# A change to a kernel

A Trainium2 kernel in raw Bass. Each change is traced through the code before it is run; then its result is given, and at the end why.

## The inputs

From the reference program:

~~~python
D_MODEL = 1024
BATCH = 1
SEQ = 1024
DEPTH = 1
MEM_LEN = 256
ROPE_THETA = 10000.0
MAX_POS_OFFSET = 1024
RET_HEADS = 4
RET_DK = 64
RET_DV = 64
RET_CHUNK = 128
RET_W = RET_HEADS * RET_DV
SGU_GROUPS = 4
SGU_DIM = 64
SGU_CHUNK = 128
SGU_W = SGU_GROUPS * SGU_DIM
MLA_HEADS = 8
MLA_Q_RANK = 256
MLA_KV_RANK = 128
MLA_NOPE = 64
MLA_ROPE = 32
MLA_V = 64
MLA_W = MLA_HEADS * MLA_V
ATTN_BLOCK = 128
D_MIX = RET_W + SGU_W + MLA_W
IN_COLS = 4 * RET_W + 2 * SGU_W + MLA_Q_RANK + MLA_KV_RANK + MLA_ROPE
XA_HEADS = 4
XA_DIM = 128
XA_W = XA_HEADS * XA_DIM
N_EXPERTS = 16
N_GROUPS = 4
EXPERTS_PER_GROUP = N_EXPERTS // N_GROUPS
TOP_K = 2
D_EXPERT = 256
DEEPNORM_ALPHA = (2 * DEPTH) ** 0.25
DEEPNORM_BETA = (8 * DEPTH) ** -0.25
LN_EPS = 1e-5
kernel_name = 'hybrid_retention_sgu_mla_moe'
~~~

The reference program's inputs, by name, type and shape:

~~~text
x: float32 [1, 1024, 1024]
mem: float32 [1, 256, 1024]
positions: int32 [1, 1024]
w_in: float32 [1, 1024, 1952]
w_out: float32 [1, 1024, 1024]
sgu_ln_g: float32 [1, 256]
sgu_ln_b: float32 [1, 256]
sgu_w: float32 [1, 4, 128, 128]
sgu_b: float32 [1, 4, 128]
mla_q_norm_g: float32 [1, 256]
mla_w_uq: float32 [1, 256, 768]
mla_kv_norm_g: float32 [1, 128]
mla_w_ukv: float32 [1, 128, 1024]
xa_wq: float32 [1, 1024, 512]
xa_wk: float32 [1, 1024, 512]
xa_wv: float32 [1, 1024, 512]
xa_wo: float32 [1, 512, 1024]
ln_mix_g: float32 [1, 1024]
ln_mix_b: float32 [1, 1024]
ln_xa_g: float32 [1, 1024]
ln_xa_b: float32 [1, 1024]
ln_moe_g: float32 [1, 1024]
ln_moe_b: float32 [1, 1024]
router_w: float32 [1024, 16]
router_bias: float32 [16]
expert_w_gate: float32 [1, 16, 1024, 256]
expert_w_up: float32 [1, 16, 1024, 256]
expert_w_down: float32 [1, 16, 256, 1024]
~~~

## The kernel

This version passes the check below. Parts that the changes do not touch are left out, as marked.

~~~python
import math
import concourse.bass as bass
import numpy as np
from concourse import mybir
f32 = mybir.dt.float32
f32r = mybir.dt.float32r
i32 = mybir.dt.int32
bf16 = mybir.dt.bfloat16
ACT = mybir.ActivationFunctionType
ALU = mybir.AluOpType
AX = mybir.AxisListType
P = 128
S, D = 1024, 1024
NT = S // P
KD = D // P
MEM = 256
RH, RD = 4, 64
# ... lines 18 to 26 left out
NE, NG, EG, DE = 16, 4, 4, 256
# ... lines 28 to 33 stand in the diff
MLA_SCALE = MQ ** -0.5
# ... lines 35 to 40 left out
C_ID, C_MASK, C_DEC, C_QDEC, C_INNER, C_ST, C_FREQ, C_TRI = 0, 128, 256, 768, 1024, 1280, 1282, 1346
# ... lines 42 to 44 left out
def constants():
# ... lines 46 to 50 left out
    for h in range(RH):
# ... lines 52 to 55 left out
        rows = slice(RD * (h % 2), RD * (h % 2) + RD)
# ... lines 57 to 66 left out
    def at(name, kib, shape, dt=f32):
        return nc.alloc_sbuf_tensor_at(name, shape, dt, offset=SBUF_BASE + int(kib * 1024))
    return at
def over(ap, shape):
    return ap.broadcast_to(shape)
def project(nc, k):
    at, A = k.at, k.dram
# ... lines 74 to 88 left out
    mv = at("mv", 205.625, [P, 2])
    rs = at("rs", 205.75, [P, 2])
    halfs = at("halfs", 205.875, [P, 2])
    junk = at("junk", 205.9375, [P, 256])
# ... lines 93 to 112 left out
    with nc.psum_tensor("unit_ps", [P, 4, 512], f32) as ps, \
# ... lines 114 to 219 left out
            def link(ins):
                chain[0] += 1
                ins.then_inc(dve_chain, 1)
                dve.wait_ge(dve_chain, chain[0])
# ... lines 224 to 310 left out
            def link(ins):
                chain[0] += 1
                ins.then_inc(pool_chain, 1)
                pool.wait_ge(pool_chain, chain[0])
# ... lines 315 to 327 left out
def prepare(nc, k):
    at, A, cst = k.at, k.dram, k.cst
# ... lines 330 to 345 left out
    ident = cst[:, C_ID:C_ID + P]
# ... lines 347 to 374 left out
    with nc.psum_tensor("banks2", [P, 8, 512], f32) as ps, \
# ... lines 376 to 480 left out
        def _(dve):
            chain = [0]
            def link(ins):
                chain[0] += 1
                ins.then_inc(dve_chain, 1)
                dve.wait_ge(dve_chain, chain[0])
            dve.memset(state[:], 0.0).then_inc(state_zeroed, 1)
            for t in range(NT):
# ... lines 489 to 525 left out
                for h in range(RH):
                    r = slice(RD * (h % 2), RD * (h % 2) + RD)
                    blk = ps[r, 6, (h // 2) * P + RD * (h % 2):(h // 2) * P + RD * (h % 2) + RD]
                    st = state[r, h // 2, r]
# ... lines 530 to 542 left out
            def link(ins):
                chain[0] += 1
                ins.then_inc(pool_chain, 1)
                pool.wait_ge(pool_chain, chain[0])
# ... lines 547 to 557 left out
def attend(nc, k):
    at, A, cst = k.at, k.dram, k.cst
    prob = at("prob", 12, [P, 2, 2, 4 * P])
    probT = at("prob_T", 20, [P, 2, 2, 4 * P])
# ... lines 562 to 569 stand in the diff
    max_ready = k.sem("max_ready")
# ... lines 571 to 576 left out
    dve_chain, zeroed = k.sem("chain3"), k.sem("zeroed")
    with nc.psum_tensor("s_ps", [P, 2, 2, 512], f32) as sps, \
            nc.psum_tensor("t_ps", [P, 2, 512], f32) as tps, \
            nc.psum_tensor("o_ps", [P, 2, 512], f32) as ops, \
            nc.Block() as block:
        @block.sync
# ... lines 583 to 593 stand in the diff
        @block.tensor
# ... lines 595 to 654 left out
        def _(dve):
            chain = [0]
            def link(ins):
                chain[0] += 1
                ins.then_inc(dve_chain, 1)
                dve.wait_ge(dve_chain, chain[0])
# ... lines 661 to 666 left out
            for u in range(len(units) + 1):
# ... lines 668 to 679 left out
                if u >= 1:
# ... lines 681 to 685 left out
                    dve.tensor_copy(probT[:, v % 2, 0, 0:(z - a) * P], tps[:, 0, 0:(z - a) * P]).then_inc(pT_copied, 1)
                    if units[v][0] and v == units.index((units[v][0], 0)) + 1:
                        take(units[v][0] - 1)
            take(NT - 1)
# ... lines 690 to 696 stand in the diff
    mlo = at("mixT_lo", 20, [P, 2, KD, P], f32r)
    wraw = k.w_out_raw
    whi = at("wo_hi", 105, [P, KD, D], f32r)
    wlo = at("wo_lo", 137, [P, KD, D], f32r)
    g = at("ln1_g", 62, [P, D])
    b = at("ln1_b", 66, [P, D])
    st = at("ln1_st", 201.5, [P, 2, 6])
    mv = at("ln1_mv", 201.625, [P, 2, 2])
    rs = at("ln1_rs", 201.75, [P, 2])
    half = at("ln1_half", 201.875, [P, 1])
    ident = cst[:, C_ID:C_ID + P]
    x1 = k.x1
    tmp = at("ln1_tmp", 202, [P, D])
# ... lines 710 to 713 left out
    loaded = k.sem("x_gains_loaded")
    w_hi, w_lo = k.sem("wo_hi_done"), k.sem("wo_lo_done")
    mix_t, m_hi, m_lo = k.sem("mix_t"), k.sem("mix_hi"), k.sem("mix_lo")
    summed, taken = k.sem("mix_summed"), k.sem("mix_taken")
    var_ready, rstd_ready = k.sem("ln1_var"), k.sem("ln1_rstd")
    dve_chain, pool_chain = k.sem("chain4"), k.sem("pool_chain4")
    with nc.psum_tensor("mixT_ps", [P, 2, 2, 512], f32) as tps, \
            nc.psum_tensor("mix_acc", [P, 2, 2, 512], f32) as acc, \
            nc.Block() as block:
# ... lines 723 to 729 stand in the diff
            for s in range(KD):
# ... lines 731 to 737 left out
        def _(pe):
# ... lines 739 to 747 left out
            for t in range(NT):
# ... lines 749 to 753 left out
                for s in range(KD):
                    if t == 0:
                        pe.wait_ge(w_lo, s + 1)
                    hi, lo = mhi[:, t % 2, s, :], mlo[:, t % 2, s, :]
# ... lines 758 to 787 left out
        def _(dve):
            chain = [0]
            def link(ins):
                chain[0] += 1
                ins.then_inc(dve_chain, 1)
                dve.wait_ge(dve_chain, chain[0])
            def rest(t):
                dve.wait_ge(m_hi, t + 1)
                dve.tensor_tensor(mlo[:, t % 2].rearrange("p s c -> p (s c)"), tps[:, t % 2].rearrange("p j c -> p (j c)"),
# ... lines 797 to 804 stand in the diff
                dve.tensor_tensor(wlo[:, s, :], wraw[:, s, :], whi[:, s, :].bitcast(f32), ALU.subtract).then_inc(w_lo, 1)
            dve.wait_ge(loaded, 160)
            for t in range(NT):
# ... lines 808 to 814 stand in the diff
                    last = dve.bn_stats(st[:, j, :], x1[:, t, 512 * j:512 * j + 512])
                link(last)
                dve.bn_aggr(mv[:, t % 2, :], st[:].rearrange("p j c -> p (j c)")).then_inc(var_ready, 1)
# ... lines 818 to 829 left out
            def link(ins):
                chain[0] += 1
                ins.then_inc(pool_chain, 1)
                pool.wait_ge(pool_chain, chain[0])
# ... lines 834 to 838 left out
def cross_attend(nc, k):
    at, A, cst = k.at, k.dram, k.cst
# ... lines 841 to 851 left out
    rw = at("router_w", 70, [P, KD, NE])
    tmp = at("ln2_tmp", 81, [P, D])
    rawo = at("xwo_raw", 89, [P, XH, D])
    v_sum, v_taken = k.sem("xv_sum"), k.sem("xv_taken")
    o_loaded, w_hi, w_lo = k.sem("xwo_loaded"), k.sem("xwo_hi_done"), k.sem("xwo_lo_done")
    rw_loaded, x2_t, x2_copied, logit = (k.sem(n) for n in ("rw_loaded", "x2_t", "x2_copied", "logit"))
    st = at("ln2_st", 201.5, [P, 2, 6])
    mv = at("ln2_mv", 201.625, [P, 2, 2])
    rs = at("ln2_rs", 201.75, [P, 2])
    half = at("ln2_half", 201.875, [P, 1])
    nmx = at("xneg_max", 202, [P, XH])
    rsum = at("xrow_sum", 202.0625, [P, XH])
    rinv = at("xrow_inv", 202.125, [P, XH])
    rb = at("router_bias", 24, [P, NE])
# ... lines 866 to 873 left out
    gate = at("gate", 27.75, [P, NT, NE])
    fits = at("fits", 28.25, [P, NT, NE])
    val = at("slot_val", 28.75, [P, NT, NE])
    beats = at("beats", 50, [P, EG, NT * NG, EG])
    gbeats = at("group_beats", 52, [P, NG, NT, NG])
    gsum = at("group_sum", 52.5, [P, NT, NG])
    best = at("best_group", 52.625, [P, NT, NG])
    sel_b = at("selected_b", 52.75, [P, NT, NE], bf16)
    over_cap = at("over_cap", 53, [P, NT, NE])
    den = at("gate_den", 53.5, [P, NT])
# ... lines 884 to 895 stand in the diff
    loaded = k.sem("gains6_loaded")
# ... lines 897 to 901 left out
    summed, taken = k.sem("xsummed"), k.sem("xtaken")
    var_ready, rstd_ready = k.sem("ln2_var"), k.sem("ln2_rstd")
    x2_made = k.sem("x2_made")
    dve_chain, pool_chain = k.sem("chain6"), k.sem("pool_chain6")
    flat = "p j c -> p (j c)"
    BATCHES = [(0, 4), (4, 6), (6, 8)]
    with nc.psum_tensor("x_tps", [P, 2, 512], f32) as tps, nc.psum_tensor("x_qps", [P, 512], f32) as qps, \
            nc.psum_tensor("x_sps", [P, 2, 512], f32) as sps, nc.psum_tensor("x_ops", [P, 512], f32) as ops, \
            nc.psum_tensor("x_acc", [P, 2, 512], f32) as acc, nc.Block(no_gpsimd_drain=True) as block:
# ... lines 911 to 1111 left out
        def _(dve):
            chain = [0]
            def link(ins):
                chain[0] += 1
                ins.then_inc(dve_chain, 1)
                dve.wait_ge(dve_chain, chain[0])
            def x_rest(t):
                dve.wait_ge(x_hi, t + 1)
                dve.tensor_tensor(xlo[:].rearrange(flat), tps[:].rearrange(flat), xhi[:].rearrange(flat).bitcast(f32), ALU.subtract)\
# ... lines 1121 to 1127 stand in the diff
                link(last)
                dve.bn_aggr(mv[:, t % 2, :], st[:].rearrange(flat)).then_inc(var_ready, 1)
            def norm(t):
# ... lines 1131 to 1138 stand in the diff
                for j in range(4):
                    if j < 3:
                        last = dve.tensor_tensor(b[:, j, :, j + 1:4], over(v[:, :, j:j + 1], [P, n, 3 - j]), v[:, :, j + 1:4], ALU.is_ge)
                    if j:
                        last = dve.tensor_tensor(b[:, j, :, 0:j], over(v[:, :, j:j + 1], [P, n, j]), v[:, :, 0:j], ALU.is_gt)
                link(last)
                link(dve.tensor_reduce(out, b.rearrange("p j n i -> p n i j"), AX.X, ALU.add))
            def rank_experts(n):
                lo, hi = BATCHES[n]
# ... lines 1148 to 1159 left out
            def choose(n):
                lo, hi = BATCHES[n]
# ... lines 1162 to 1164 left out
                link(dve.tensor_tensor(sel[:, t, :].rearrange("p t (g e) -> p (t g) e", e=EG), rank[:, t].rearrange("p t g e -> p (t g) e"),
                                       over(best[:, t, :].rearrange("p t g -> p (t g)")[:, :, None], [P, NG * (hi - lo), EG]), ALU.mult))
                dve.tensor_copy(sel_b[:, t, :], sel[:, t, :]).then_inc(chosen, 1)
                link(dve.tensor_tensor(gate[:, t, :], sel[:, t, :], score[:, t, :], ALU.mult))
# ... lines 1169 to 1176 stand in the diff
                dve.wait_ge(placed, n + 1)
                at_row = sps[:, n % 2, 0:NE * (hi - lo)].rearrange("p (t e) -> p t e", e=NE)
                dve.scalar_tensor_tensor(fits[:, t, :], at_row, float(CAP) + 0.5, sel[:, t, :], ALU.is_lt, ALU.mult)
                link(dve.tensor_tensor(val[:, t, :], at_row, over(base[:].rearrange("p g e -> p (g e)")[:, None, :], [P, hi - lo, NE]), ALU.add))
                link(dve.tensor_tensor(val[:, t, :], val[:, t, :], fits[:, t, :], ALU.mult))
                dve.tensor_reduce(code[:, t, 0], val[:, t, :], AX.X, ALU.max)
# ... lines 1183 to 1201 stand in the diff
            x_rest(0)
            take_values(0)
            for t in range(NT + 1):
# ... lines 1205 to 1223 left out
                if t == 0:
# ... lines 1225 to 1227 left out
                    for s in range(XH):
                        dve.wait_ge(w_hi, s + 1)
                        dve.tensor_tensor(k.xwo_lo[:, s, :], rawo[:, s, :], k.xwo_hi[:, s, :].bitcast(f32), ALU.subtract).then_inc(w_lo, 1)
                if t == NT:
                    number(0)
# ... lines 1233 to 1235 left out
                    rank_experts(0)
# ... lines 1237 to 1255 stand in the diff
        def _(pool):
            chain = [0]
            def link(ins):
# ... lines 1259 to 1299 stand in the diff
    hh = at("h", 143, [P, 2, CAP])
# ... lines 1301 to 1307 stand in the diff
    nmean = at("z_neg_mean", 149.59375, [P, 2])
    sq = at("z_squares", 149.625, [P, 2])
    rs = at("z_rstd", 149.65625, [P, 2])
# ... lines 1311 to 1320 stand in the diff
    ysum, z_made, z_stored, held, held_sp = (k.sem(x) for x in ("y_sum", "z_made", "z_stored", "held", "held_sp"))
# ... lines 1322 to 1326 left out
    BANK = [0, 1, 2, 0]
# ... lines 1328 to 1333 left out
    with nc.psum_tensor("rowsT_ps", [P, 3, 512], f32) as tps, nc.psum_tensor("h_ps", [P, 2, 512], f32) as hps, \
            nc.psum_tensor("y_ps", [P, 3, 512], f32) as yps, nc.Block(no_gpsimd_drain=True) as block:
        @block.sync
        def _(sp):
            k.any_over["sp"] = sp.value_load(k.over_flag[0:1, 0:1], min_val=0, max_val=2 * S)
            def hold(sem, value):
                sp.wait_ge(sem, value)
# ... lines 1341 to 1355 stand in the diff
                    sp.dma_start(dn_raw[:], A["w_dn"][bass.ds(n(1, 1), 1)].rearrange("a s p n -> p (a s) n")).then_inc(dn_loaded, 16)
                if not isinstance(e, int):
                    hold(gsum, n(2, 2))
                    sp.dma_start(gate_up[:, b], A["w_gu"][bass.ds(n(1, 2), 1)].rearrange("a s p n -> p (a s) n")).then_inc(gu_loaded[b], 16)
                hold(z_stored, n(32, 128))
                for c in range(2):
                    hold(z_made, n(4, 2 * c + 6))
                    sp.dma_start(k.z_dram[bass.ds(n(CAP, c * P), ROWS[c]), :], z[c][:]).then_inc(z_stored, 16)
# ... lines 1364 to 1367 left out
        def _(pool):
            k.any_over["pool"] = pool.value_load(k.over_flag[0:1, 0:1], min_val=0, max_val=2 * S)
# ... lines 1370 to 1412 stand in the diff
                hold(var_made, n(1, 1))
                hold(out_made, n(2, 2))
                pool.tensor_tensor(rs[:], sq[:], half[:], ALU.pow).then_inc(rstd_made, 1)
                for c in range(2):
                    hold(out_made, n(2, c + 3))
                    pool.indirect_dma_start(A["out"], bass.IndirectOffsetOnAxis(ap=ids[0:ROWS[c], b, c, 1:2], axis=0), o[c][:], None,
                                            bounds_check=S - 1, oob_is_err=False).then_inc(out_scattered, 16)
# ... lines 1420 to 1422 left out
            pool.wait_ge(z_stored, 32 * NE + 128)
        @block.tensor
        def _(pe):
            k.any_over["pe"] = pe.value_load(k.over_flag[0:1, 0:1], min_val=0, max_val=2 * S)
# ... lines 1427 to 1435 stand in the diff
                pe.wait_ge(x_done, n(1, 1))
# ... lines 1437 to 1446 left out
                def down(u, f):
                    c, j = UNITS[u]
                    w = 2 * f + j
                    hi, lo = (t[:, f, c * P:c * P + ROWS[c]] for t in (hhi, hlo))
# ... lines 1451 to 1467 left out
        def _(act):
            k.any_over["act"] = act.value_load(k.over_flag[0:1, 0:1], min_val=0, max_val=2 * S)
            def rows_over():
                for j in range(2):
                    act.activation(xT[:, 4 * j:4 * j + 4, 0:P], tps[:, j, :].rearrange("p (s c) -> p s c", c=P), ACT.Copy)
                act.activation(xT[:, :, P:CAP], tps[:, 2, 0:KD * B1].rearrange("p (s c) -> p s c", c=B1), ACT.Copy).then_inc(x_done, 1)
            def split_down(b):
# ... lines 1475 to 1480 stand in the diff
            rows_over()
            def step(n, h, e, b, last):
                for m in range(2):
                    act.wait_ge(gsum, n(2, m + 1))
                    act.wait_ge(hmul, n(2, m + 1))
                    act.activation(act_g[:, m, :], hps[:, m, 0:CAP], ACT.Silu).then_inc(silu, 1)
# ... lines 1487 to 1496 left out
                for c in range(2):
                    act.wait_ge(mean_made, n(2, c + 1))
                    act.wait_ge(rstd_made, n(1, 1))
                    act.activation(junk[0:ROWS[c], :], z[c][:], ACT.Square, bias=nmean[0:ROWS[c], c:c + 1], accum_out=sq[0:ROWS[c], c:c + 1]).then_inc(squared, 1)
# ... lines 1501 to 1503 left out
        def _(dve):
            k.any_over["dve"] = dve.value_load(k.over_flag[0:1, 0:1], min_val=0, max_val=2 * S)
            def split_down(b, n):
# ... lines 1507 to 1523 stand in the diff
                    dve.tensor_tensor(hh[:, m, :], act_g[:, m, :], hps[:, m, CAP:2 * CAP], ALU.mult).then_inc(hmul, 1)
# ... lines 1525 to 1537 stand in the diff
                    dve.wait_ge(z_made, n(4, 2 * c + 6))
                    dve.scalar_tensor_tensor(nmean[r, c:c + 1], zsum[r, c, 0:1], zsum[r, c, 1:2], share[r, :], ALU.add, ALU.mult).then_inc(mean_made, 1)
                for c in range(2):
                    r = slice(0, ROWS[c])
                    dve.wait_ge(mean_made, n(2, c + 1))
                    dve.wait_ge(out_made, n(2, c + 1))
                    dve.scalar_tensor_tensor(tmp[c][:], z[c][:], nmean[r, c:c + 1], g[r, :], ALU.add, ALU.mult).then_inc(centred, 1)
# ... lines 1545 to 1550 stand in the diff
    at, A, cst = k.at, k.dram, k.cst
# ... lines 1552 to 1555 left out
    gate = at("ov_gate", 72, [P, 2, P])
    hid = at("ov_hidden", 73, [P, 2, P])
    wgt = at("ov_weight", 74, [P, 1])
    ysb = at("ov_y", 76, [P, D])
    ident = cst[:, C_ID:C_ID + P]
    x2 = k.x1
# ... lines 1562 to 1567 left out
    tmp = at("ov_ln_tmp", 88, [P, D])
    st, mv, rs, half = at("ov_st", 92, [P, 2, 6]), at("ov_mv", 92.125, [P, 2]), at("ov_rs", 92.25, [P, 1]), at("ov_half", 92.375, [P, 1])
    gathered, gains, half_made = k.sem("ov_gathered"), k.sem("ov_gains"), k.sem("ov_half_made")
    chain, var_made, out_made, stored = k.sem("ov_chain"), k.sem("ov_var_made"), k.sem("ov_out_made"), k.sem("ov_stored")
# ... lines 1572 to 1578 left out
    with nc.psum_tensor("ovT_ps", [P, 2, 512], f32) as tps, nc.psum_tensor("ov_h_ps", [P, 512], f32) as hps, \
            nc.psum_tensor("ov_y_ps", [P, 2, 512], f32) as yps, nc.Block(no_gpsimd_drain=True) as block:
        @block.sync
        def _(sp):
            with sp.If(k.any_over["sp"] > 0):
                def expert(e):
                    sp.wait_ge(w_used, e + 1)
                    sp.dma_start(gu[:], A["w_gu"][bass.ds(e, 1)].rearrange("a s p n -> p (a s) n")).then_inc(w_loaded, 16)
                    sp.dma_start(dn[:], A["w_dn"][bass.ds(e, 1)].rearrange("a s p n -> p (a s) n")).then_inc(w_loaded, 16)
                sp.dma_start(g[:], over(A["ln_moe_g"], [P, D])).then_inc(gains, 16)
                sp.dma_start(b_[:], over(A["ln_moe_b"], [P, D])).then_inc(gains, 16)
                sp.sem_inc(w_used, 1)
# ... lines 1591 to 1597 stand in the diff
            with pool.If(k.any_over["pool"] > 0):
# ... lines 1599 to 1605 stand in the diff
                    pool.wait_ge(var_made, t + 1)
                    pool.tensor_tensor(rs[:], mv[:, 1:2], half[:], ALU.pow).then_inc(rstd_made, 1)
# ... lines 1608 to 1646 left out
        def _(dve):
            with dve.If(k.any_over["dve"] > 0):
                for t in range(NT):
                    dve.wait_ge(turned, t + 1)
                    dve.tensor_copy(xT[:, t].rearrange("p s c -> p (s c)"), tps[:].rearrange("p j c -> p (j c)")).then_inc(copied, 1)
                dve.wait_ge(copied, NT)
                dve.wait_ge(gathered, 16 * NT)
                def tile(n, e, t):
                    dve.wait_ge(y_out, n + 1)
                    dve.tensor_copy(xs[:], xT[:, bass.ds(t, 1)].rearrange("p t s c -> p (t s) c")).then_inc(staged, 1)
                    dve.tensor_copy(wgt[:], k.comb_over[:, bass.ds(t, 1), bass.ds(e, 1)].rearrange("p t e -> p (t e)")).then_inc(weighted, 1)
                    dve.wait_ge(silu, n + 1)
# ... lines 1659 to 1665 stand in the diff
                over_all(dve, lambda e: None, tile)
# ... lines 1667 to 1673 stand in the diff
                    dve.wait_ge(chain, 4 * t + 1)
                    dve.bn_aggr(mv[:], st[:].rearrange("p j c -> p (j c)")).then_inc(chain, 1)
                    dve.wait_ge(chain, 4 * t + 2)
                    dve.tensor_scalar(mv[:, 1:2], mv[:, 1:2], EPS / ALPHA ** 2, None, ALU.add).then_inc(var_made, 1)
                    dve.scalar_tensor_tensor(tmp[:], x, mv[:, 0:1], g[:], ALU.subtract, ALU.mult).then_inc(chain, 1)
                    dve.wait_ge(chain, 4 * t + 3)
                    dve.wait_ge(rstd_made, t + 1)
                    dve.scalar_tensor_tensor(x, tmp[:], rs[:], b_[:], ALU.mult, ALU.add).then_inc(out_made, 1)
                    dve.wait_ge(out_made, t + 1)
                    dve.sem_inc(chain, 1)
def program(nc, A, upto=99):
    k = Shared()
    k.dram = A
    k.at = at = placer(nc)
    k.sem = nc.alloc_semaphore
# ... lines 1689 to 1706 left out
    k.wukv = at("w_ukv", 198, [P, 2 * MW])
# ... lines 1708 to 1733 stand in the diff
        def sem(name):
            used.append(nc.alloc_semaphore(name))
            return used[-1]
        k.sem = sem
# ... lines 1738 to 1781 left out
~~~

## The check

Each version is built for the chip and then run in the instruction-level simulator with its race detector on. The run must end, and the outputs must be finite and agree with the reference within bounds. A version can fail by a data race, a semaphore race, a deadlock, NaN or inf, wrong values, a read of memory that it has not written, or a refusal by the build. The simulator fills memory that was never written with NaN and refuses most reads of bytes that still belong to an earlier tile.

## Change 1, to the kernel above

~~~diff
--- before.py
+++ after.py
@@ -28,6 +28,8 @@
 CAP = 176
 SLOTS = NE * CAP
 NOWHERE = 65535
+ROW = D + NE + 4
+R_HIGH, R_LOW = D + NE, D + NE + 1
 RUN = [g * EG + e for e in range(EG) for g in range(NG)]
 EPS = 1e-5
 ALPHA = 2.0 ** 0.25
@@ -562,8 +564,7 @@
     nmx = at("neg_max", 28, [P, 2, 2])
     rsum = at("row_sum", 28.0625, [P, NT, MH])
     rinv = at("row_inv", 28.5, [P, NT, MH])
-    zeros = at("zeros", 185, [P, D])
-    no_info = at("no_info", 189, [P, (SLOTS // P) * 4])
+    zeros = at("zeros", 185, [P, ROW])
     ident = cst[:, C_ID:C_ID + P]
     units = [(i, h) for i in range(NT) for h in range(0, MH, 2 if i < 4 else 1)]
     scored = k.sem("scored")
@@ -583,11 +584,10 @@
         def _(sp):
             for s in range(KD):
                 sp.dma_start(k.w_out_raw[:, s, :], A["w_out"][s * P:(s + 1) * P, :]).then_inc(k.w_out_loaded, 16)
-            sp.wait_ge(zeroed, 2)
+            sp.wait_ge(zeroed, 1)
             for t in range(SLOTS // P):
                 sp.dma_start(k.xs_dram[t * P:(t + 1) * P, :], zeros[:]).then_inc(k.rows_zeroed, 16)
-                sp.dma_start(k.z_dram[t * P:(t + 1) * P, :], zeros[:]).then_inc(k.rows_zeroed, 16)
-            sp.dma_start(k.info_dram.rearrange("(p r) c -> p (r c)", p=P), no_info[:]).then_inc(k.rows_zeroed, 16)
+                sp.dma_start(k.z_dram[t * P:(t + 1) * P, :], zeros[:, 0:D]).then_inc(k.rows_zeroed, 16)
         def parts(u):
             i, h = units[u]
             return [(h, 0, i + 1), (h + 1, 0, i + 1)] if i < 4 else [(h, 0, 4), (h, 4, i + 1)]
@@ -690,7 +690,6 @@
         @block.gpsimd
         def _(pool):
             pool.memset(zeros[:], 0.0).then_inc(zeroed, 1)
-            pool.memset(no_info[:].bitcast(i32), NOWHERE).then_inc(zeroed, 1)
 def mix_out(nc, k):
     at, A, cst = k.at, k.dram, k.cst
     mhi = at("mixT_hi", 12, [P, 2, KD, P], f32r)
@@ -723,7 +722,7 @@
         @block.sync
         def _(sp):
             for t in range(NT):
-                sp.dma_start(x1[:, t, :], A["x"][t * P:(t + 1) * P, :]).then_inc(loaded, 16)
+                sp.dma_start(x1[:, t, 0:D], A["x"][t * P:(t + 1) * P, :]).then_inc(loaded, 16)
             sp.dma_start(g[:], over(A["ln_mix_g"], [P, D])).then_inc(loaded, 16)
             sp.dma_start(b[:], over(A["ln_mix_b"], [P, D])).then_inc(loaded, 16)
             sp.wait_ge(w_lo, KD)
@@ -797,8 +796,8 @@
                                   mhi[:, t % 2].rearrange("p s c -> p (s c)").bitcast(f32), ALU.subtract).then_inc(m_lo, 1)
             def norm(t):
                 dve.wait_ge(rstd_ready, t + 1)
-                link(dve.scalar_tensor_tensor(tmp[:], x1[:, t, :], mv[:, t % 2, 0:1], g[:], ALU.subtract, ALU.mult))
-                link(dve.scalar_tensor_tensor(x1[:, t, :], tmp[:], rs[:, t % 2:t % 2 + 1], b[:], ALU.mult, ALU.add))
+                link(dve.scalar_tensor_tensor(tmp[:], x1[:, t, 0:D], mv[:, t % 2, 0:1], g[:], ALU.subtract, ALU.mult))
+                link(dve.scalar_tensor_tensor(x1[:, t, 0:D], tmp[:], rs[:, t % 2:t % 2 + 1], b[:], ALU.mult, ALU.add))
             rest(0)
             for s in range(KD):
                 dve.wait_ge(w_hi, s + 1)
@@ -808,7 +807,7 @@
                 if t + 1 < NT:
                     rest(t + 1)
                 dve.wait_ge(summed, t + 1)
-                dve.scalar_tensor_tensor(x1[:, t, :], x1[:, t, :], ALPHA, acc[:, t % 2].rearrange("p j c -> p (j c)"), ALU.mult, ALU.add)\
+                dve.scalar_tensor_tensor(x1[:, t, 0:D], x1[:, t, 0:D], ALPHA, acc[:, t % 2].rearrange("p j c -> p (j c)"), ALU.mult, ALU.add)\
                    .then_inc(taken, 1)
                 dve.wait_ge(taken, t + 1)
                 for j in range(2):
@@ -884,12 +883,8 @@
     code = at("slot_code", 53.5625, [P, NT, 2])
     none = at("no_slot", 53.625, [P, NT, 2])
     base = at("expert_base", 29.25, [P, NG, EG])
-    comb = at("combine", 29.375, [P, NT, NE])
-    of_slot = at("of_slot", 54, [P, NT, 2, NE])
     ovsum = at("over_sum", 53.9375, [P, 1], bf16)
     neg_done, chosen, placed, slots_made = k.sem("neg_exp_done"), k.sem("chosen"), k.sem("placed"), k.sem("slots_made")
-    info_made = k.info_made
-    info_i = k.info[:].bitcast(i32)
     weights_made, ov_made, ov_sum, consts_made = k.sem("weights_made"), k.sem("over_made"), k.sem("over_summed"), k.sem("consts6")
     ident = cst[:, C_ID:C_ID + P]
     x1 = k.x1
@@ -1121,7 +1116,7 @@
                    .then_inc(x_lo, 1)
             def residual(t):
                 dve.wait_ge(summed, t + 1)
-                dve.scalar_tensor_tensor(x1[:, t, :], x1[:, t, :], ALPHA, acc[:].rearrange(flat), ALU.mult, ALU.add).then_inc(taken, 1)
+                dve.scalar_tensor_tensor(x1[:, t, 0:D], x1[:, t, 0:D], ALPHA, acc[:].rearrange(flat), ALU.mult, ALU.add).then_inc(taken, 1)
                 dve.wait_ge(taken, t + 1)
                 for j in range(2):
                     last = dve.bn_stats(st[:, j, :], x1[:, t, 512 * j:512 * j + 512])
@@ -1131,8 +1126,8 @@
                 if t == 0:
                     dve.wait_ge(loaded, 48)
                 dve.wait_ge(rstd_ready, t + 1)
-                link(dve.scalar_tensor_tensor(tmp[:], x1[:, t, :], mv[:, t % 2, 0:1], g[:], ALU.subtract, ALU.mult))
-                dve.scalar_tensor_tensor(x1[:, t, :], tmp[:], rs[:, t % 2:t % 2 + 1], b[:], ALU.mult, ALU.add).then_inc(x2_made, 1)
+                link(dve.scalar_tensor_tensor(tmp[:], x1[:, t, 0:D], mv[:, t % 2, 0:1], g[:], ALU.subtract, ALU.mult))
+                dve.scalar_tensor_tensor(x1[:, t, 0:D], tmp[:], rs[:, t % 2:t % 2 + 1], b[:], ALU.mult, ALU.add).then_inc(x2_made, 1)
                 dve.wait_ge(x2_made, t + 1)
             def rank_of(out, b, v):
                 n = v.shape[1]
@@ -1169,8 +1164,8 @@
                 link(dve.tensor_reduce(den[:, t], gate[:, t, :], AX.X, ALU.add))
                 link(dve.tensor_scalar(den[:, t], den[:, t], ALPHA, None, ALU.mult))
                 link(dve.reciprocal(den[:, t], den[:, t]))
-                dve.tensor_tensor(comb[:, t, :], gate[:, t, :], over(den[:, t][:, :, None], [P, hi - lo, NE]), ALU.mult)\
-                   .then_inc(weights_made, 1)
+                dve.tensor_tensor(x1[:, t, D:D + NE].rearrange("p t (e g) -> p t g e", g=NG), gate[:, t, :].rearrange("p t (g e) -> p t g e", e=EG),
+                                  over(den[:, t][:, :, None, None], [P, hi - lo, NG, EG]), ALU.mult).then_inc(weights_made, 1)
             def number(n):
                 lo, hi = BATCHES[n]
                 t = slice(lo, hi)
@@ -1183,19 +1178,9 @@
                 link(dve.tensor_reduce(code[:, t, 1], val[:, t, :], AX.X, ALU.add))
                 link(dve.tensor_tensor(code[:, t, 1], code[:, t, 1], code[:, t, 0], ALU.subtract))
                 link(dve.tensor_scalar(none[:, t, :], code[:, t, :], 0.5, float(NOWHERE + 1), ALU.is_lt, ALU.mult))
-                dve.scalar_tensor_tensor(k.slot[:, t, :], code[:, t, :], -1.0, none[:, t, :], ALU.add, ALU.add).then_inc(slots_made, 1)
-            def describe(n):
-                lo, hi = BATCHES[n]
-                t = slice(lo, hi)
-                dve.wait_ge(slots_made, n + 1)
-                dve.wait_ge(weights_made, n + 1)
-                if n == 0:
-                    dve.wait_ge(consts_made, 5)
-                shape = [P, hi - lo, 2, NE]
-                link(dve.tensor_tensor(of_slot[:, t], over(val[:, t, None, :], shape), over(code[:, t, :, None], shape), ALU.is_equal))
-                link(dve.tensor_tensor(of_slot[:, t], of_slot[:, t], over(comb[:, t, None, :], shape), ALU.mult))
-                dve.tensor_reduce(k.info[:, t, :, 0], of_slot[:, t], AX.X, ALU.add).then_inc(info_made, 1)
-                dve.tensor_copy(info_i[:, t, 0, 1], k.slot[:, t, 1]).then_inc(info_made, 1)
+                link(dve.scalar_tensor_tensor(k.slot[:, t, :], code[:, t, :], -1.0, none[:, t, :], ALU.add, ALU.add))
+                dve.tensor_copy(x1[:, t, R_HIGH], k.slot[:, t, 0])
+                dve.tensor_scalar(x1[:, t, R_LOW], k.slot[:, t, 1], float(-NOWHERE), None, ALU.add).then_inc(slots_made, 1)
             def take_values(m):
                 dve.wait_ge(v_sum, m + 1)
                 dve.tensor_copy(k.xv[:, m, :], acc[:, m, :]).then_inc(v_taken, 1)
@@ -1237,19 +1222,17 @@
             norm(NT - 1)
             rank_experts(1)
             choose(1)
+            number(1)
             rank_experts(2)
-            number(1)
             choose(2)
             number(2)
-            for n in range(3):
-                describe(n)
             dve.wait_ge(slots_made, 3)
             link(dve.tensor_tensor(over_cap[:], sel[:], fits[:], ALU.subtract))
             link(dve.tensor_reduce(den[:, 0:1], over_cap[:], AX.XY, ALU.add))
             dve.tensor_copy(ovsum[:], den[:, 0:1]).then_inc(ov_made, 1)
             dve.wait_ge(weights_made, 3)
             dve.tensor_tensor(k.comb_over[:].rearrange("p t (e g) -> p t g e", g=NG), over_cap[:].rearrange("p t (g e) -> p t g e", e=EG),
-                              comb[:].rearrange("p t (g e) -> p t g e", e=EG), ALU.mult)
+                              x1[:, :, D:D + NE].rearrange("p t (e g) -> p t g e", g=NG), ALU.mult)
             dve.wait_ge(ov_sum, 1)
             link(dve.tensor_copy(k.over_flag[:], ops[0:1, 0:1]))
         @block.gpsimd
@@ -1259,41 +1242,44 @@
                 chain[0] += 1
                 ins.then_inc(pool_chain, 1)
                 pool.wait_ge(pool_chain, chain[0])
-            def scatter(n):
+            def scatter(n, tiles):
                 pool.wait_ge(slots_made, n + 1)
-                if n == 0:
-                    pool.wait_ge(k.rows_zeroed, 16 * (2 * (SLOTS // P) + 1))
-                for t in range(*BATCHES[n]):
+                pool.wait_ge(weights_made, n + 1)
+                if tiles[0] == 0:
+                    pool.wait_ge(consts_made, 5)
+                    pool.wait_ge(k.rows_zeroed, 16 * 2 * (SLOTS // P))
+                for t in tiles:
                     pool.wait_ge(x2_made, t + 1)
                     for j in range(2):
                         pool.indirect_dma_start(k.xs_dram, bass.IndirectOffsetOnAxis(ap=k.slot[:, t, j:j + 1], axis=0), x1[:, t, :], None,
-                                                bounds_check=SLOTS - 1, oob_is_err=False)\
-                            .then_inc(k.rows_scattered, 16)
+                                                bounds_check=SLOTS - 1, oob_is_err=False).then_inc(k.rows_scattered, 16)
             imprecise = dict(allow_small_or_imprecise_dtypes=True)
             pool.memset(ones[:], 1.0).then_inc(consts_made, 1)
             pool.tensor_copy(tri[:], cst[:, C_TRI:C_TRI + P]).then_inc(consts_made, 1)
             pool.iota(base[:], [[CAP, NG], [NG * CAP, EG]], base=0, channel_multiplier=0, **imprecise).then_inc(consts_made, 1)
-            pool.memset(info_i, NOWHERE).then_inc(consts_made, 1)
-            pool.wait_ge(consts_made, 4)
-            pool.iota(info_i[:, :, 0, 2], [[P, NT]], base=0, channel_multiplier=1).then_inc(consts_made, 1)
+            pool.iota(x1[:, :, R_LOW + 1], [[P, NT]], base=-NOWHERE, channel_multiplier=1, **imprecise).then_inc(consts_made, 1)
+            pool.memset(x1[:, :, R_LOW + 2:ROW], 0.0).then_inc(consts_made, 1)
             link(pool.memset(half[:], -0.5))
             for t in range(NT):
+                if t == NT - 1:
+                    scatter(0, [0])
                 pool.wait_ge(var_ready, t + 1)
                 link(pool.tensor_scalar(mv[:, t % 2, 1:2], mv[:, t % 2, 1:2], EPS, None, ALU.add))
                 pool.tensor_tensor(rs[:, t % 2:t % 2 + 1], mv[:, t % 2, 1:2], half[:], ALU.pow).then_inc(rstd_ready, 1)
-            for n in range(3):
-                scatter(n)
+            scatter(0, [1, 2, 3])
+            scatter(1, [4, 5])
+            scatter(2, [6, 7])
 def experts(nc, k):
     at, A, cst = k.at, k.dram, k.cst
     B1 = CAP - P
     ROWS = (P, B1)
     dn_hi = at("e_dn_hi", 12, [P, 2, 4, 512], f32r)
     dn_lo = at("e_dn_lo", 28, [P, 2, 4, 512], f32r)
-    rows = [[at(f"x_rows{b}{c}", 44 + 8 * c + 4 * b, [ROWS[c], D]) for c in range(2)] for b in range(2)]
-    z = [at(f"z{c}", 60 + 4 * c, [ROWS[c], D]) for c in range(2)]
-    tmp = [at(f"ln3_tmp{c}", 68 + 4 * c, [ROWS[c], D]) for c in range(2)]
-    o = [at(f"ln3_out{c}", 76 + 4 * c, [ROWS[c], D]) for c in range(2)]
-    junk = at("ln3_junk", 84, [P, D])
+    rows = [at(f"x_rows{b}", 44 + 8.25 * b, [P, 2, ROW]) for b in range(2)]
+    z = [at(f"z{c}", 60.5 + 4 * c, [ROWS[c], D]) for c in range(2)]
+    tmp = [at(f"ln3_tmp{c}", 68.5 + 4 * c, [ROWS[c], D]) for c in range(2)]
+    o = [at(f"ln3_out{c}", 76.5 + 4 * c, [ROWS[c], D]) for c in range(2)]
+    junk = at("ln3_junk", 84.5, [P, D])
     g, b_ = k.g3, k.b3
     gate_up, dn_raw = k.e_gu, k.e_dn
     xT = at("xgT", 137, [P, KD, CAP])
@@ -1301,7 +1287,9 @@
     act_g = at("silu_g", 144.5, [P, 2, CAP])
     hhi = at("h_hi", 146, [P, 2, CAP], f32r)
     hlo = at("h_lo", 147.5, [P, 2, CAP], f32r)
-    info = at("slot_info", 149, [P, NE, 2, 4])
+    slot_id = at("slot_number", 149, [P, NE, 2])
+    is_high = at("slot_is_high", 149.25, [P, 2, 2])
+    where = at("slot_where", 149.28125, [P, 2, 2])
     wgt = at("slot_weight", 149.5, [P, 2, 2])
     ids = at("slot_ids", 149.53125, [P, 2, 2, 2], i32)
     zsum = at("z_sums", 149.5625, [P, 2, 2])
@@ -1311,10 +1299,11 @@
     half = at("minus_half", 149.6875, [P, 2])
     share = at("minus_share", 149.71875, [P, 1])
     ident = cst[:, C_ID:C_ID + P]
-    info_i = info[:].bitcast(i32)
     gu_loaded, dn_loaded = k.gu_loaded, k.dn_loaded
     rows_loaded = [k.sem("rows_loaded_even"), k.sem("rows_loaded_odd")]
-    info_loaded, consts_made, weight_read, ids_read = k.sem("info_loaded"), k.sem("consts7"), k.sem("weight_read"), k.sem("ids_read")
+    consts_made, weight_read, ids_read = k.sem("consts7"), k.sem("weight_read"), k.sem("ids_read")
+    stats_cleared = k.sem("stats_cleared")
+    fields_cleared, high_known, placed_at = k.sem("fields_cleared"), k.sem("high_known"), k.sem("placed_at")
     rows_t, x_done = k.sem("rows_t"), k.sem("xT_done")
     dn_hi_done, dn_lo_done = k.sem("dn_hi_done"), k.sem("dn_lo_done")
     gsum, silu, hmul, hhi_done, hlo_done = k.sem("gu_sum"), k.sem("silu_done"), k.sem("h_mul"), k.sem("hhi_done"), k.sem("hlo_done")
@@ -1341,15 +1330,11 @@
                 sp.sem_inc(held_sp, 1)
             def fetch(row, b):
                 for c in range(2):
-                    sp.dma_start(rows[b][c][:], k.xs_dram[bass.ds(row + c * P, ROWS[c]), :]).then_inc(rows_loaded[b], 16)
+                    sp.dma_start(rows[b][0:ROWS[c], c, :], k.xs_dram[bass.ds(row + c * P, ROWS[c]), :]).then_inc(rows_loaded[b], 16)
             sp.wait_ge(k.rows_scattered, 16 * 2 * NT)
+            sp.wait_ge(fields_cleared, 2)
             for e in range(2):
                 fetch(e * CAP, e)
-            sp.wait_ge(k.info_scattered, 16 * 2 * NT)
-            sp.wait_ge(consts_made, 1)
-            slots = k.info_dram.rearrange("(n c) w -> c n w", c=CAP)
-            for c in range(2):
-                sp.dma_start(info[0:ROWS[c], :, c, :], slots[c * P:c * P + ROWS[c]]).then_inc(info_loaded, 16)
             def step(n, h, e, b, last):
                 if not last:
                     hold(dn_lo_done, n(4, 4))
@@ -1370,43 +1355,33 @@
             def hold(sem, value):
                 pool.wait_ge(sem, value)
                 pool.sem_inc(held, 1)
-            pool.memset(info_i, NOWHERE).then_inc(consts_made, 1)
-            pool.wait_ge(k.info_made, 6)
-            for t in range(NT):
-                for j in range(2):
-                    pool.indirect_dma_start(k.info_dram, bass.IndirectOffsetOnAxis(ap=k.slot[:, t, j:j + 1], axis=0), k.info[:, t, j, :], None,
-                                            bounds_check=SLOTS - 1, oob_is_err=False).then_inc(k.info_scattered, 16)
             pool.sem_inc(z_stored, 128)
             pool.sem_inc(out_free, 2)
             pool.sem_inc(rstd_made, 1)
-            pool.wait_ge(consts_made, 1)
-            pool.memset(sq[:], float(D)).then_inc(consts_made, 1)
-            pool.memset(zsum[:], 0.0).then_inc(consts_made, 1)
+            imprecise = dict(allow_small_or_imprecise_dtypes=True)
+            pool.iota(slot_id[:], [[CAP, NE], [P, 2]], base=0, channel_multiplier=1, **imprecise).then_inc(consts_made, 1)
             pool.memset(half[:], -0.5).then_inc(consts_made, 1)
-            pool.memset(share[:], -1.0 / D).then_inc(consts_made, 1)
-            pool.memset(rs[:], 1.0).then_inc(consts_made, 1)
-            for c in range(2):
-                pool.memset(tmp[c][:], 0.0).then_inc(consts_made, 1)
-            pool.wait_ge(consts_made, 8)
-            pool.wait_ge(info_loaded, 32)
-            def read_info(e, b):
-                pool.tensor_copy(wgt[:, b, :], info[:, bass.ds(e, 1), :, 0].rearrange("p a c -> p (a c)")).then_inc(weight_read, 1)
-                pool.tensor_copy(ids[:, b], info_i[:, bass.ds(e, 1), :, 1:3].rearrange("p a c w -> p (a c) w")).then_inc(ids_read, 1)
+            pool.wait_ge(consts_made, 2)
+            def read_fields(col, n, b):
+                pool.tensor_copy(wgt[:, b, :], rows[b][:, :, bass.ds(col, 1)].rearrange("p c w -> p (c w)")).then_inc(weight_read, 1)
+                hold(high_known, n)
+                pool.tensor_tensor(where[:], rows[b][:, :, R_LOW:R_LOW + 2], over(is_high[:, b, :, None], [P, 2, 2]), ALU.mult).then_inc(placed_at, 1)
+                hold(placed_at, n)
+                pool.tensor_scalar(ids[:, b], where[:], float(NOWHERE), None, ALU.add).then_inc(ids_read, 1)
+                hold(ids_read, n)
             def gather_low(b):
                 for c in range(2):
-                    pool.indirect_dma_start(rows[b][c][:], None, k.z_dram, bass.IndirectOffsetOnAxis(ap=ids[0:ROWS[c], b, c, 0:1], axis=0),
+                    pool.indirect_dma_start(rows[b][0:ROWS[c], c, 0:D], None, k.z_dram, bass.IndirectOffsetOnAxis(ap=ids[0:ROWS[c], b, c, 0:1], axis=0),
                                             bounds_check=SLOTS - 1, oob_is_err=False).then_inc(low_gathered[b], 16)
-            read_info(0, 0)
             pool.wait_ge(rows_t, 1)
-            pool.wait_ge(ids_read, 1)
+            read_fields(D, 1, 0)
             gather_low(0)
             def step(n, h, e, b, last):
                 if not last:
                     hold(z_made, n(4, 4))
-                    read_info(n(1, 1), 1 - b)
-                    hold(ids_read, n(1, 2))
+                    hold(rows_t, n(1, 2))
+                    read_fields(n(1, D + 1), n(1, 2), 1 - b)
                     hold(z_stored, n(32, 64))
-                    hold(rows_t, n(1, 2))
                     gather_low(1 - b)
                 hold(squared, n(2, 2))
                 pool.tensor_scalar(sq[:], sq[:], 1.0 / D, EPS / ALPHA ** 2, ALU.mult, ALU.add).then_inc(var_made, 1)
@@ -1427,9 +1402,9 @@
             def turn(b, n):
                 pe.wait_ge(rows_loaded[b], n)
                 for s in range(KD):
-                    pe.transpose(tps[:, s // 4, (s % 4) * P:(s % 4 + 1) * P], rows[b][0][:, s * P:(s + 1) * P], ident)
+                    pe.transpose(tps[:, s // 4, (s % 4) * P:(s % 4 + 1) * P], rows[b][:, 0, s * P:(s + 1) * P], ident)
                 for s in range(KD):
-                    last = pe.transpose(tps[:, 2, s * B1:(s + 1) * B1], rows[b][1][:, s * P:(s + 1) * P], ident[0:B1, 0:B1])
+                    last = pe.transpose(tps[:, 2, s * B1:(s + 1) * B1], rows[b][0:B1, 1, s * P:(s + 1) * P], ident[0:B1, 0:B1])
                 last.then_inc(rows_t, 1)
             turn(0, 32)
             def step(n, h, e, b, last):
@@ -1475,6 +1450,7 @@
                 for s in range(4):
                     act.activation(dn_hi[:, b, s, :], dn_raw[:, s, :], ACT.Copy).then_inc(dn_hi_done, 1)
             act.sem_inc(ysum, 8)
+            act.wait_ge(stats_cleared, 6)
             act.wait_ge(dn_loaded, 16)
             split_down(0)
             act.wait_ge(rows_t, 1)
@@ -1507,17 +1483,28 @@
                 for s in range(4):
                     dve.wait_ge(dn_hi_done, n(4, s + 1))
                     dve.tensor_tensor(dn_lo[:, b, s, :], dn_raw[:, s, :], dn_hi[:, b, s, :].bitcast(f32), ALU.subtract).then_inc(dn_lo_done, 1)
+            def know_high(e, b):
+                dve.tensor_tensor(is_high[:, b, :], rows[b][:, :, R_HIGH], slot_id[:, bass.ds(e, 1), :].rearrange("p a c -> p (a c)"), ALU.is_equal)\
+                   .then_inc(high_known, 1)
             def put_out(n):
                 dve.wait_ge(rstd_made, n(1, 1))
                 dve.wait_ge(out_free, n(1, 1))
                 for c in range(2):
                     r = slice(0, ROWS[c])
                     dve.scalar_tensor_tensor(o[c][:], tmp[c][:], rs[r, c:c + 1], b_[r, :], ALU.mult, ALU.add).then_inc(out_made, 1)
+            for b in range(2):
+                dve.memset(rows[b][:, 1, D:ROW], 0.0).then_inc(fields_cleared, 1)
             dve.sem_inc(hmul, 2)
             dve.sem_inc(z_made, 4)
             split_down(0, lambda a, c: c)
             dve.wait_ge(k.gains_loaded, 32)
-            dve.wait_ge(consts_made, 8)
+            dve.memset(sq[:], float(D)).then_inc(stats_cleared, 1)
+            dve.memset(zsum[:], 0.0).then_inc(stats_cleared, 1)
+            dve.memset(share[:], -1.0 / D).then_inc(stats_cleared, 1)
+            dve.memset(rs[:], 1.0).then_inc(stats_cleared, 1)
+            for c in range(2):
+                dve.memset(tmp[c][:], 0.0).then_inc(stats_cleared, 1)
+            dve.wait_ge(stats_cleared, 6)
             def step(n, h, e, b, last):
                 for m in range(2):
                     dve.wait_ge(silu, n(2, m + 1))
@@ -1525,13 +1512,16 @@
                     dve.wait_ge(hhi_done, n(2, m + 1))
                     dve.tensor_tensor(hlo[:, m, :], hh[:, m, :], hhi[:, m, :].bitcast(f32), ALU.subtract).then_inc(hlo_done, 1)
                 put_out(n)
+                if not last:
+                    dve.wait_ge(rows_t, n(1, 2))
+                    know_high(n(1, 1), 1 - b)
                 dve.wait_ge(weight_read, n(1, 1))
                 dve.wait_ge(low_gathered[b], h(32, 32))
                 dve.wait_ge(z_stored, n(32, 128))
                 for u, (c, j) in enumerate(UNITS):
                     r, f = slice(0, ROWS[c]), slice(512 * j, 512 * j + 512)
                     dve.wait_ge(ysum, n(4, u + 9))
-                    dve.scalar_tensor_tensor(z[c][:, f], yps[r, BANK[u], :], wgt[r, b, c:c + 1], rows[b][c][:, f], ALU.mult, ALU.add,
+                    dve.scalar_tensor_tensor(z[c][:, f], yps[r, BANK[u], :], wgt[r, b, c:c + 1], rows[b][r, c, f], ALU.mult, ALU.add,
                                              accum_out=zsum[r, c, j:j + 1]).then_inc(z_made, 1)
                 for c in range(2):
                     r = slice(0, ROWS[c])
@@ -1545,6 +1535,9 @@
                 if not last:
                     split_down(1 - b, lambda a, c: n(a, a + c))
                 dve.wait_ge(centred, n(2, 2))
+            dve.wait_ge(consts_made, 2)
+            dve.wait_ge(rows_t, 1)
+            know_high(0, 0)
             steps(dve, step)
             put_out(lambda a, c: NE * a + c)
 def overflow(nc, k):
@@ -1591,7 +1584,7 @@
                 over_all(sp, expert, None)
                 for t in range(NT):
                     sp.wait_ge(out_made, t + 1)
-                    sp.dma_start(A["out"][t * P:(t + 1) * P, :], x2[:, t, :]).then_inc(stored, 16)
+                    sp.dma_start(A["out"][t * P:(t + 1) * P, :], x2[:, t, 0:D]).then_inc(stored, 16)
                 sp.wait_ge(stored, 16 * NT)
         @block.gpsimd
         def _(pool):
@@ -1599,7 +1592,7 @@
                 pool.memset(half[:], -0.5).then_inc(half_made, 1)
                 pool.wait_ge(turned, NT)
                 for t in range(NT):
-                    pool.indirect_dma_start(x2[:, t, :], None, k.z_dram, bass.IndirectOffsetOnAxis(ap=k.slot[:, t, 0:1], axis=0),
+                    pool.indirect_dma_start(x2[:, t, 0:D], None, k.z_dram, bass.IndirectOffsetOnAxis(ap=k.slot[:, t, 0:1], axis=0),
                                             bounds_check=SLOTS - 1, oob_is_err=False).then_inc(gathered, 16)
                 pool.wait_ge(half_made, 1)
                 for t in range(NT):
@@ -1659,7 +1652,7 @@
                     dve.tensor_tensor(hid[:].rearrange("p f c -> p (f c)"), gate[:].rearrange("p f c -> p (f c)"), hps[:, 2 * P:4 * P], ALU.mult)\
                        .then_inc(h_made, 1)
                     dve.wait_ge(y_out, n + 2)
-                    x = x2[:, bass.ds(t, 1), :].rearrange("p t c -> p (t c)")
+                    x = x2[:, bass.ds(t, 1), 0:D].rearrange("p t c -> p (t c)")
                     dve.tensor_tensor(x, x, ysb[:], ALU.add).then_inc(added, 1)
                 dve.sem_inc(added, 1)
                 dve.sem_inc(y_out, 1)
@@ -1667,7 +1660,7 @@
                 dve.wait_ge(added, NE * NT + 1)
                 dve.wait_ge(gains, 32)
                 for t in range(NT):
-                    x = x2[:, t, :]
+                    x = x2[:, t, 0:D]
                     for j in range(2):
                         last = dve.bn_stats(st[:, j, :], x2[:, t, 512 * j:512 * j + 512])
                     last.then_inc(chain, 1)
@@ -1708,26 +1701,24 @@
     k.wsg = at("sgu_wT", 202, [P, SG, P])
     k.gq, k.gkv, k.sgb = at("q_norm_g", 10, [P, 2]), at("kv_norm_g", 10.0625, [P, 1]), at("sgu_bias", 10.125, [P, SG])
     k.up_loaded, k.up_ready = k.sem("up_loaded"), k.sem("up_ready")
-    k.x1 = at("x1", 169, [P, NT, D])
+    k.x1 = at("x1", 169, [P, NT, ROW])
     k.wk, k.wv, k.kv_loaded = at("xa_wk_raw", 30, [P, KD, XW]), at("xa_wv_raw", 46, [P, KD, XW]), k.sem("kv_loaded")
     k.wq_hi, k.wq_lo = at("wq_hi", 105, [P, KD, XW], f32r), at("wq_lo", 121, [P, KD, XW], f32r)
     k.xwo_hi, k.xwo_lo = at("xwo_hi", 137, [P, XH, D], f32r), at("xwo_lo", 153, [P, XH, D], f32r)
     k.memT = at("memT", 73, [P, KD, MEM])
     k.xkT, k.xv = at("xkT", 12, [P, XH, MEM]), at("xv", 16, [P, 2, XW])
-    k.xs_dram = nc.dram_tensor("slot_rows", [SLOTS, D], f32).ap()
-    k.info_dram = nc.dram_tensor("slot_info", [SLOTS, 4], f32).ap()
+    k.xs_dram = nc.dram_tensor("slot_rows", [SLOTS, ROW], f32).ap()
     k.z_dram = nc.dram_tensor("slot_sums", [SLOTS, D], f32).ap()
-    k.rows_scattered, k.rows_zeroed, k.info_scattered = k.sem("rows_scattered"), k.sem("rows_zeroed"), k.sem("info_scattered")
+    k.rows_scattered, k.rows_zeroed = k.sem("rows_scattered"), k.sem("rows_zeroed")
     k.slot = at("slots", 11, [P, NT, 2], i32)
     k.any_over = {}
     k.over_flag = at("over_flag", 11.0625, [1, 1], i32)
     k.comb_over = at("combine_over", 11.125, [P, NT, NE])
-    k.info = at("token_info", 11.625, [P, NT, 2, 4])
     k.e_gu = at("e_gate_up", 105, [P, 2, KD, 512])
     k.e_dn = at("e_down_raw", 89, [P, 4, 512])
     k.gu_loaded, k.dn_loaded = [k.sem("gate_up_loaded_even"), k.sem("gate_up_loaded_odd")], k.sem("down_loaded")
     k.g3, k.b3 = at("ln3_g", 97, [P, D]), at("ln3_b", 101, [P, D])
-    k.gains_loaded, k.info_made = k.sem("ln3_gains_loaded"), k.sem("info_made")
+    k.gains_loaded = k.sem("ln3_gains_loaded")
     phases = [project, prepare, attend, mix_out, cross_attend, experts, overflow]
     for i, f in enumerate(phases[:upto]):
         used = []
~~~

### Trace

1. Hunks in order.
 - Constants: `ROW` = 1024+16+4 = 1044, `R_HIGH` = 1040, `R_LOW` = 1041.
 - attend: `zeros` becomes [P, ROW] at 185, `no_info` and its DMA go, and the `zeroed` wait is 1.
 - mix_out: x1 accesses are sliced `0:D`.
 - cross_attend: `comb`, `of_slot` and `describe` go. Weights and slot fields go into x1 columns 1024 to 1043, `number(1)` moves earlier, and `scatter` takes tiles and new waits.
 - experts: `rows` is one [P, 2, ROW] tensor per parity, z/tmp/o/junk move by 0.5 KiB, and `info` is replaced by `slot_id`, `is_high` and `where`. New semaphores are `stats_cleared`, `fields_cleared`, `high_known` and `placed_at`, and the memsets of `sq`, `zsum`, `share`, `rs` and `tmp` move to DVE.
 - overflow: x2 is sliced `0:D`.
 - program: `k.x1 = at("x1", 169, [P, NT, ROW])`, `xs_dram` is [SLOTS, ROW], and `info_dram`, `k.info` and their semaphores go.

2. attend. `zeros` takes 1044*4 = 4176 bytes from 185 KiB, ending at 189.08, past 189, where `no_info` used to start. Only one increment of `zeroed` remains, and the wait asks for 1. The zeroing DMAs are 2 per 128 slots, and 16*176 = 2816 slots give 22 tiles, so `rows_zeroed` reaches 16*44. `pool.wait_ge(k.rows_zeroed, 16 * 2 * (SLOTS // P))` asks for 704, the same number. Closed.

3. Does the larger x1 fit its place? In bytes per partition: 8*1044*4 = 33408 = 32.625 KiB. It starts at 169 KiB, so it ends at 201.625 KiB. The old x1 was 32 KiB and ended at 201. Neighbours in mix_out are `st = at("ln1_st", 201.5, [P, 2, 6])`, 48 bytes, then `mv` at 201.625 and `rs` at 201.75. `mv` starts exactly at x1's end and is clear. `st` starts 32.5 KiB = 33280 bytes after 169, which is float 8320 of x1. Tile 7 starts at float 7*1044 = 7308, so `st` begins at column 1012 of tile 7. Its 12 floats are x1[:, 7, 1012:1024]. No hunk moves `ln1_st`. The overlap hits live activation columns, not the new fields.

4. Is tile 7 live while `st` is written? All eight x tiles are loaded at the start, and DVE passes `dve.wait_ge(loaded, 160)` (8 tiles plus 2 gain vectors, 10*16) before its loop. At t = 0, `last = dve.bn_stats(st[:, j, :], x1[:, t, 512 * j:512 * j + 512])` with j = 0 and 1 writes six floats each. Columns 1012:1018 and 1018:1024 of tile 7 lose the input. Trips 1 to 6 overwrite them again. These writes come after the load by a semaphore, so the load itself does not race. The data is lost.

5. Last trip, t = 7. `dve.scalar_tensor_tensor(x1[:, t, 0:D], x1[:, t, 0:D], ALPHA, ...)` takes the statistics of tile 6 as residual in columns 1012:1024, and `dve.wait_ge(taken, t + 1)` follows. Then j = 0 reads columns 0:512 and writes `st[:, 0]`, i.e. x1[:, 7, 1012:1018]. Directly behind it j = 1 reads x1[:, 7, 512:1024], which includes those six floats. Only `link(last)` after the loop waits, so nothing stands between the write at j = 0 and the read at j = 1. The Trainium skill's page "VectorE: DVE Perf Modes" says the DRAIN after every DVE op does not make a same-engine read-after-write safe and that AWS's compiler treats one as needing a semaphore. This is an unordered access pair on SBUF bytes, present on every schedule. Before the change the two calls touched disjoint bytes.

6. Without that race, would values survive? Column 1012:1024 of tokens 896 to 1023 would carry statistics in place of x, and mean and variance for those rows would include them. The values are finite and wrong. cross_attend repeats it: `st = at("ln2_st", 201.5, [P, 2, 6])` is written by `residual(t)` from t = 0, while tile 7 holds its normalised rows. The PE lines that read x1 there are left out, so a cross-engine race is not claimed. The DVE pair at t = 7 recurs if `residual` follows the same j loop, which is printed.

7. New fields in x1. Weights are written in (e g) order through `"p t (e g) -> p t g e"`, and `scatter` waits for `weights_made`, `slots_made` and `consts_made` 5 (memset, tri, base, iota, memset: five before it). `R_HIGH` and `R_LOW` follow a linked write of `k.slot`. The copy to `R_HIGH` has no increment, but the next DVE instruction carries `slots_made`, and the VectorE queue is strict FIFO. Whether that FIFO also covers completion of the earlier write is not stated in so many words, and this is not the deciding point.

8. Decode. With is_high = 1, `where` = (low-65535, token-65535), and adding 65535 returns both. With 0 it returns 65535, above `SLOTS - 1` and `S - 1`, so it is dropped. For an unused row 0 the zero `R_HIGH` equals slot 0, yet its fields are 0 and give 65535 too. All values are below 2^24, so fp32 is exact. Closed.

9. experts space. Each `rows` is 2*1044*4 = 8352 bytes = 8.156 KiB: 44 to 52.16 and 52.25 to 60.41, below z at 60.5. z, tmp and o end at 68.5, 76.5 and 84.5, and junk ends at 88.5, below `e_down_raw` at 89. `slot_id` takes 128 bytes from 149, and `is_high` and `where` take 16 each in separate places. Closed.

10. experts order. Partitions 48 to 127 of rows[b][:, 1] fields are cleared by the two DVE memsets, and SP waits `fields_cleared` 2 before `fetch`, so the whole-partition reads in `know_high` and `read_fields` find written bytes. First trip: PE raises `rows_t` to 1, then DVE raises `high_known` to 1, and Pool's `hold(high_known, n)` with n = 1 passes. DVE's wait on `rows_t` n(1, 2) comes before its wait on `ysum`. PE's `turn` order is partly left out, so no hang is claimed. `stats_cleared` gets six increments (sq, zsum, share, rs, two tmp), matching both waits of 6. Closed.

11. Weighing. The certain fault is the 48-byte overlap of `ln1_st` with x1[:, 7, 1012:1024]. It corrupts values from t = 0, but that shows only in the output comparison. The unordered write and read between the two `bn_stats` at t = 7 occurs inside the run, which the race detector should stop in mix_out. Wrong values would be the result if that pair were tolerated. The forecast is a data race first.

Verdict before the run: it fails with a data race (chance of passing: 4 in 100).

### Result

The version read memory that it had not written, or went out of bounds.

~~~text
RuntimeError: Attempt to read data for sbuf tensor x1_72 (id: 29) accessed memory that's potentially conflicting with
  - ln1_st_4489 (line 70, 
~~~

## Trying a fix

Step 3 found this fault: `x1_72` is the `[P, NT, ROW]` tensor and `ln1_st_4489` is `st` at 201.5, inside its tile 7. The message is cut after `line 70`. A repair must supply 48 bytes outside `x1`; `ln2_st` has the same slip.

~~~diff
--- before.py
+++ after.py
@@ -700,5 +700,5 @@
     g = at("ln1_g", 62, [P, D])
     b = at("ln1_b", 66, [P, D])
-    st = at("ln1_st", 201.5, [P, 2, 6])
+    st = at("ln1_st", 201.6875, [P, 2, 6])
     mv = at("ln1_mv", 201.625, [P, 2, 2])
     rs = at("ln1_rs", 201.75, [P, 2])
@@ -855,5 +855,5 @@
     o_loaded, w_hi, w_lo = k.sem("xwo_loaded"), k.sem("xwo_hi_done"), k.sem("xwo_lo_done")
     rw_loaded, x2_t, x2_copied, logit = (k.sem(n) for n in ("rw_loaded", "x2_t", "x2_copied", "logit"))
-    st = at("ln2_st", 201.5, [P, 2, 6])
+    st = at("ln2_st", 201.6875, [P, 2, 6])
     mv = at("ln2_mv", 201.625, [P, 2, 2])
     rs = at("ln2_rs", 201.75, [P, 2])
~~~

Each `st` now runs from 201.6875 to 201.734375 KiB. `x1` ends at 201.625, `mv` ends at 201.640625 and `rs` starts at 201.75, so both phases have room and no semaphore count changes. The remaining risk is a left-out tensor in that gap, or a second fault in the new order of `number(1)`, the early `scatter(0, [0])`, or the wait on `rows_t` in `experts`, each of which rests partly on left-out lines. A pass is likely. Chance of passing: 83 in 100.

The patched version deadlocked.

~~~text
DeadlockException: Deadlock detected!
simulate(): machine quiescent with 15 timeline(s) still parked — deadlock:
  Core 0: DVE waits for ACT, ACT waits for DVE.
  The program has branches, so an instruction said to be still to come may never run.
  Core 0: DVE is stuck at I-8061 (TensorTensor, kernel.py:1485): dn_hi_done (Sem175) is 0 and must be >= 1. ACT I-7883 (Activation, kernel.py:1451) 
~~~

### A second try, on top of the first

The first fault is gone; a deadlock that it hid now shows. The message says DVE is stuck with `dn_hi_done` at 0, needing 1, and names ACT at line 1451; it is cut after that. On ACT, the added `act.wait_ge(stats_cleared, 6)` stands before `split_down(0)`, the only early source of `dn_hi_done`. On DVE, `split_down(0, lambda a, c: c)` waits for `dn_hi_done` and stands before all six `stats_cleared` memsets. Each engine waits for what the other does next. Step 10 counted the six increments, not their place. The repair must supply them ahead of DVE's `split_down`. Moving the memsets, rather than ACT's wait, also frees ACT from `k.gains_loaded`, whose producer is left out.

~~~diff
--- before.py
+++ after.py
@@ -1497,6 +1497,4 @@
             dve.sem_inc(hmul, 2)
             dve.sem_inc(z_made, 4)
-            split_down(0, lambda a, c: c)
-            dve.wait_ge(k.gains_loaded, 32)
             dve.memset(sq[:], float(D)).then_inc(stats_cleared, 1)
             dve.memset(zsum[:], 0.0).then_inc(stats_cleared, 1)
@@ -1505,4 +1503,6 @@
             for c in range(2):
                 dve.memset(tmp[c][:], 0.0).then_inc(stats_cleared, 1)
+            split_down(0, lambda a, c: c)
+            dve.wait_ge(k.gains_loaded, 32)
             dve.wait_ge(stats_cleared, 6)
             def step(n, h, e, b, last):
~~~

The six memsets now depend on no wait, so `stats_cleared` reaches 6, ACT runs its `split_down(0)`, and DVE's copy receives `dn_hi_done`. The count is unchanged, and DVE still waits for 6 before the steps. The memset tensors are private to `experts` and take no bytes of `e_down_raw` at 89. What remains is a later cycle through `rows_t` and `high_known` or a race in left-out lines; the printed order shows neither, so a pass is likely. Chance of passing: 83 in 100.

The patched version passed the check.

The run confirms that both faults are gone and that the second patch ends the deadlock (not run on a chip). It cures it: the memsets keep their count and only come earlier, and nothing of the change is given up. "The repair must supply them ahead of DVE's `split_down`" is too strong: ACT's wait placed after its own `split_down(0)` would break the cycle too. The `ln2_st` move was not tested alone.

## Why change 1 failed

The check refuses most reads of bytes that belong to another tile, and the message reports a read through `x1` of bytes that conflict with `ln1_st`. Before the change, x1 ended at 201 KiB, below both `st` tensors. The deadlock has its own rule: an engine must not wait for an increment that another raises only after a wait for something that the first raises later than its own wait. Before, Pool made these initial values, outside the ACT and DVE cycle.

A chip would be harmed (not run): the addresses coincide, so twelve input columns of tile 7 are lost.

The trace in hindsight. Steps 3 and 4 had the overlap. Step 5 saw that the residual at t = 7 "takes the statistics of tile 6", but did not apply the check's printed refusal of reads of another tile's bytes. Step 11 then said the corruption "shows only in the output comparison" and chose the later `bn_stats` pair. The residual comes before that pair, which points to the refused read and not to a data race.

Step 10 is false too. It counted six increments of `stats_cleared` and closed, without looking at what DVE waits for before them. The first patched version showed the deadlock that this missed.

The `bn_stats` pair of step 5 goes with the move of `ln1_st`, since the two calls touch disjoint bytes again in the patched version.

To carry over. When a tensor at a fixed address grows, compute its new end against every neighbour, and test the first read of shared bytes against the ownership check before looking for a race. When initial writes move to another engine, check what that engine waits for before them, as well as the count.
